# A change to a kernel

A Trainium2 kernel in raw Bass. Each change is traced through the code before it is run; then its result is given, and at the end why.

## The inputs

From the reference program:

~~~python
D_MODEL = 1024
BATCH = 1
SEQ = 128
DEPTH = 2
DEC_BATCH = 1
DEC_SEQ = 1024
PAST_LEN = 128
GRID_W = 64
CHUNK = 64
Q_BLOCK = 128
CONV_W = 3
EPS = 1e-6
GDN_HEADS = 4
GDN_DK = 128
GDN_DV = 128
GDN_WIDTH = GDN_HEADS * GDN_DV
N_HEADS = 8
KV_HEADS = 2
HEAD_DIM = 64
GROUP = N_HEADS // KV_HEADS
ATTN_WIDTH = N_HEADS * HEAD_DIM
KV_WIDTH = KV_HEADS * HEAD_DIM
ATTN_SCALE = HEAD_DIM ** -0.5
ROT_AXIS = HEAD_DIM // 2
ROPE_BASE = 10000.0
SSM_HEADS = 16
SSM_HEAD_DIM = 64
D_INNER = SSM_HEADS * SSM_HEAD_DIM
SSM_GROUPS = 2
SSM_STATE = 128
SSM_XBC = D_INNER + 2 * SSM_GROUPS * SSM_STATE
IN_SPLITS = (3 * GDN_WIDTH, GDN_WIDTH, 2 * GDN_HEADS, 2 * GDN_HEADS,
             ATTN_WIDTH, KV_WIDTH, KV_WIDTH, ATTN_WIDTH,
             SSM_XBC, D_INNER, 2 * SSM_HEADS,
             3 * D_MODEL)
IN_WIDTH = sum(IN_SPLITS)
kernel_name = 'hybrid_gdn_gqa_ssd_prefix_dit_step'
~~~

The reference program's inputs, by name, type and shape:

~~~text
x_prompt: float32 [1, 128, 1024]
x_sample: float32 [1, 1024, 1024]
cache_k: float32 [1, 2, 128, 2, 64]
cache_v: float32 [1, 2, 128, 2, 64]
state_gdn: float32 [1, 2, 2, 4, 128, 128]
state_ssm: float32 [1, 2, 2, 16, 64, 128]
c: float32 [1, 1024]
c_ctx: float32 [1024]
norm_w: float32 [2, 1024]
w_mod: float32 [2, 1024, 3072]
b_mod: float32 [2, 3072]
w_in: float32 [2, 1024, 9008]
gdn_conv_w: float32 [2, 3, 1536]
gdn_a_log: float32 [2, 2, 4]
gdn_dt_bias: float32 [2, 2, 4]
gdn_norm_w: float32 [2, 128]
attn_q_norm: float32 [2, 64]
attn_k_norm: float32 [2, 64]
ssm_conv_w: float32 [2, 3, 1536]
ssm_conv_b: float32 [2, 1536]
ssm_a_log: float32 [2, 2, 16]
ssm_dt_bias: float32 [2, 2, 16]
ssm_d: float32 [2, 16]
ssm_norm_w: float32 [2, 1024]
w_branch_a: float32 [2, 512, 1024]
w_branch_b: float32 [2, 512, 1024]
w_branch_c: float32 [2, 1024, 1024]
w_out: float32 [2, 1024, 1024]
final_norm_w: float32 [1024]
~~~

## The kernel

This version passes the check below. Parts that the changes do not touch are left out, as marked.

~~~python
from contextlib import ExitStack
import numpy as np
import concourse.bass as bass
from concourse import mybir
ALU = mybir.AluOpType
ACT = mybir.ActivationFunctionType
F32 = mybir.dt.float32
F32R = mybir.dt.float32r
AX_X = mybir.AxisListType.X
P = 128
DEPTH = 2
D_MODEL = 1024
KT = D_MODEL // P
SAMPLE = 1024
PROMPT = 128
T = SAMPLE + PROMPT
NT = T // P
NS = SAMPLE // P
# ... lines 19 to 21 left out
SH, SP_, SG, SN = 16, 64, 2, 128
PAST = 128
IN_WIDTH = 9008
GW = 256
THIRD = T // 3
# ... lines 27 to 44 left out
SOLVE = 32
C_ID, C_TRI, C_STRICT, C_ONE, C_NEG = 0, 1, 3, 5, 6
# ... lines 47 to 77 left out
def backbone_kernel(nc, A, O, table, rope_table):
    with ExitStack() as ctx:
# ... lines 80 to 86 left out
        x_d = dram("x_d", [KT, P, T])
# ... lines 88 to 93 left out
        adiag_d = dram("adiag_d", [2, P, SOLVE * SOLVE])
        adiag_p_d = dram("adiag_p_d", [2, 16, SOLVE * SOLVE])
# ... lines 96 to 109 left out
        def place(r, name, shape, dt=F32):
            size = (int(np.prod(shape[1:])) * 4 + 31) // 32 * 32
            assert r[1] + size <= r[2], (name, r, size)
            t = nc.alloc_sbuf_tensor_at(name, shape, dt, offset=r[1])
            r[1] += size
            return t
        def fresh(r):
            return [r[0], r[0], r[2]]
# ... lines 118 to 124 left out
        half_gate = fixed("half_gate", [P, KT, 2])
# ... lines 126 to 147 left out
        WT = region(6 * KT * GW * 4)
        EV = region(229344 - top[0])
# ... lines 150 to 164 left out
        x_sb = place(a, "x_sb", [P, KT, T])
# ... lines 166 to 173 left out
        wide = [place(a, f"wide{n}", [P, T]) for n in range(2)]
# ... lines 175 to 221 left out
        u_raw = place(a, "u_raw", [P, 3, SOLVE * SOLVE])
# ... lines 223 to 272 left out
        a = fresh(EV)
# ... lines 274 to 278 left out
        a = fresh(EV)
        prob = [place(a, f"prob{n}", [P, T]) for n in range(2)]
        prob_t = [place(a, f"prob_t{n}", [P, 9, P]) for n in range(2)]
        a = fresh([ACTV[2] - 12288, 0, ACTV[2]])
# ... lines 283 to 291 stand in the diff
        dec = {}
        at_pre, at_s2 = list(at_dec[0]), [at_dec[0][1] + 1728, at_dec[0][1] + 1728, at_dec[0][2]]
# ... lines 294 to 308 left out
        PSUM = ctx.enter_context(nc.psum_tensor("PSUM", [P, 4096], F32))
        def bank(n, width=512, at=0):
            return PSUM[:, 512 * n + at:512 * n + at + width]
        def acc(b):
            return PSUM[:, 1536 * b:1536 * b + 1536].rearrange("p (c n) -> p c n", n=512)[:, :, 0:THIRD]
        def thirds(x):
            return x.rearrange("p (c n) -> p c n", n=THIRD)
        ident = cst[:, C_ID]
        ones = cst[:, C_ONE]
        block = ctx.enter_context(nc.Block())
        phase_done = sem("phase_done")
        waits_held = sem("waits_held")
        cst_in = sem("cst_in")
        ssm_s_out = sem("ssm_s_out")
        tok_turned = sem("tok_turned")
        first_c = sem("first_c")
# ... lines 325 to 327 left out
        mod_used = sem("mod_used")
# ... lines 329 to 331 left out
        x_in_sb = sem("x_in_sb")
# ... lines 333 to 374 left out
        beta_in = sem("beta_in")
# ... lines 376 to 401 left out
        x_new = sem("x_new")
        tok_in = [sem(f"tok_in{i}") for i in range(2)]
        f_out = [sem(f"f_out{i}") for i in range(2)]
# ... lines 405 to 413 left out
        wide_free = [sem(f"wide_free{i}") for i in range(2)]
        wide_in = [sem(f"wide_in{i}") for i in range(2)]
        x_out = [sem(f"x_out{i}") for i in range(2)]
# ... lines 417 to 435 left out
        def barrier(e, l, k):
            e.sem_inc(waits_held, 1)
            e.drain().then_inc(phase_done, 1)
            e.wait_ge(phase_done, l * 5 * NPH + 5 * (k + 2))
            e.sem_inc(waits_held, 1)
        def arrive(e, l, k):
            e.sem_inc(waits_held, 1)
            e.drain().then_inc(phase_done, 1)
        def first_barrier(e):
            e.drain().then_inc(phase_done, 1)
            e.wait_ge(phase_done, 5)
# ... lines 447 to 468 left out
        def cols(t):
            return slice(t * P, t * P + P) if isinstance(t, int) else bass.ds(t * P, P)
# ... lines 471 to 478 left out
        def blocks_out(e, t, d):
            for c in range(4):
                at = slice(c * SOLVE, (c + 1) * SOLVE)
                src = g_out[t % 2][at, 6 * d].rearrange("p (h t) -> p h t", t=P)[:, :, at]
                dst = adiag_d[d, c * 32 + t * 4:c * 32 + t * 4 + 4] if t < NS else adiag_p_d[d].rearrange("(h c) n -> c h n", c=4)[c]
                e.dma_start(dst.rearrange("h (j i) -> j h i", i=SOLVE), src).then_inc((g_pstored if d else g_stored)[t % 2], 16)
# ... lines 485 to 516 left out
        def split_group(dve, l, n, p, m, kt):
            dve.wait_ge(w_loaded[p], 16 * split_count(l, m) + 16)
            dve.wait_ge(acc_ready[1], l * NG + n + 1)
            dve.tensor_copy(w_hi[p][:, 0:kt], w_raw[p][:, 0:kt])
            dve.drain()
            dve.tensor_tensor(w_lo[p][:, 0:kt], w_raw[p][:, 0:kt], w_hi[p][:, 0:kt].bitcast(F32),
                              ALU.subtract).then_inc(w_ready[p], 1)
        def multiply_group(pe, l, n, p, m, kt, x_hi, x_lo):
            pe.wait_ge(w_ready[p], split_count(l, m) + 2)
            for b in range(2):
                pe.wait_ge(acc_free[b], l * NG + n + 1)
                for c in range(3):
                    lo, hi = c * THIRD, (c + 1) * THIRD
                    dst = bank(3 * b + c, THIRD)
                    for k in range(kt):
# ... lines 532 to 534 left out
                        pe.matmul(dst, wh, x_lo[:, k, lo:hi], start=False, stop=False)
                        last = pe.matmul(dst, wl, x_hi[:, k, lo:hi], start=False, stop=(k == kt - 1))
# ... lines 537 to 544 left out
        def _(sp):
# ... lines 546 to 551 left out
            for t in range(NT):
                if t >= 2:
# ... lines 554 to 569 stand in the diff
                    if kind == "kv_small":
                        load_group(sp, l, 0, base // 2, win[:, :, col:col + GW])
# ... lines 572 to 593 left out
                for c in range(4):
                    at = slice(c * SOLVE, (c + 1) * SOLVE)
                    sp.dma_start(beta_p[at, 0:2], betarow_d[:, 0:NS * GH, at].rearrange("d r j -> r d j")).then_inc(beta_in, 16)
                for d in range(2):
                    sp.dma_start(beta_p[32 * d:32 * d + 16, 2], betarow_d[d, NS * GH:].rearrange("h (c j) -> (h c) j", c=4)).then_inc(beta_in, 16)
                for t in range(NT):
                    g_store(t)
                for p in range(2):
# ... lines 602 to 614 stand in the diff
                        ain_load(i * 2 + (p + 2), p)
                sp.wait_ge(transposed, nth(l, 7, 1, 5))
                ain_load(8, 0)
                sp.wait_ge(transposed, nth(l, 8, 1, 5))
                sp.dma_start(ain[1][:, 0], A["cache_k"][0, l].rearrange("t g d -> t (g d)")).then_inc(x_in_sb, 16)
                sp.dma_start(v_all[:, NT], A["cache_v"][0, l].rearrange("t g d -> t (g d)")).then_inc(x_in_sb, 16)
                sp.wait_ge(qk_done, l * NT + 9)
                sp.dma_start(O["cache_k"][0, l].rearrange("t g d -> t (g d)"), qk[0][:, AH:10].rearrange("p h d -> p (h d)")).then_inc(kv_out, 16)
                sp.dma_start(O["cache_v"][0, l].rearrange("t g d -> t (g d)"), v_all[:, NS]).then_inc(kv_out, 16)
                sp.wait_ge(kv_out, l * 32 + 32)
                barrier(sp, l, 3)
                def zb_load(t):
                    sp.dma_start(z_b[:], proj_d[B_ZB:B_ZB + 4, :, cols(t)].rearrange("k p t -> p k t")).then_inc(zb_in, 16)
                def ob_store(t, p):
                    sp.wait_ge(gated, nth(l, t, 0, 3) + 1)
                    sp.dma_start(obz_d[:, :, cols(t)].rearrange("k p t -> p k t"), o_bz[p][:]).then_inc(ob_out[p], 16)
# ... lines 631 to 640 left out
                for p in range(2):
                    sp.wait_ge(ob_out[p], (l + 1) * (5 - p) * 16)
                    sp.sem_inc(waits_held, 1)
                barrier(sp, l, 4)
                def xin_load(t, p):
                    sp.dma_start(xin[p][:], proj_d[B_XBC:B_XBC + 12, :, cols(t)].rearrange("k p t -> p k t")).then_inc(tile_in[p], 16)
# ... lines 647 to 659 left out
                def ssm_loads(i, p):
                    for d in range(2):
                        t = scan_tile(i, d)
                        sp.dma_start(xs[d][p][:], ssm_tok_d[d][t]).then_inc(scan_in[d][p], 16)
                        sp.dma_start(c_t[d][p][:], proj_d[B_XBC + 10:B_XBC + 12, :, cols(t)].rearrange("k p t -> p k t")).then_inc(scan_in[d][p], 16)
# ... lines 665 to 676 left out
                for d in range(2):
                    sp.wait_ge(ssm_s_out, l * 2 + d + 1)
                    sp.dma_start(O["state_ssm"][0, l, d].rearrange("(b h) p n -> (h p) b n", h=2), s_io[d][:]).then_inc(states_out, 16)
                sp.wait_ge(states_out, l * 64 + 32)
                barrier(sp, l, 6)
                def z_loads(buf, blk, n_blk, k, besides):
                    def load(t, p):
                        sp.dma_start(buf[p][:], proj_d[blk:blk + n_blk, :, cols(t)].rearrange("k p t -> p k t")).then_inc(tile_in[p], 16)
# ... lines 685 to 701 left out
                def branch(base, name, gate, begun=0):
                    for j in range(4):
                        if j >= begun:
                            branch_weights(base, name, j)
                        for b in range(2):
                            sp.wait_ge(wide_free[b], l * 16 + base - G_SSM + j + 1)
                            sp.dma_start(wide[b][:], proj_d[j * 2 + (gate + b)] if gate is not None else x_d[j * 2 + b]).then_inc(wide_in[b], 16)
                branch(G_SSM, "w_branch_c", B_GATE + 16, 2)
                barrier(sp, l, 8)
                def tile_loads(t):
                    for d in range(2):
                        tt = tile_of(t, d)
                        sp.dma_start(g_t[d][t % 2][:], gdn_tile_d[tt, :, 3 * d:3 * d + 4]).then_inc(scan_in[d][t % 2], 16)
                        sp.dma_start(qk_t[d][t % 2][:], proj_d[B_GDN:B_GDN + 8, :, cols(tt)].rearrange("k p t -> p k t")).then_inc(scan_in[d][t % 2], 16)
# ... lines 716 to 735 left out
                for d in range(2):
                    sp.wait_ge(state[d], (l + 1) * 22)
                    sp.dma_start(O["state_gdn"][0, l, d].rearrange("h k v -> k h v"), gd[d]["S"][:]).then_inc(states_out, 16)
# ... lines 739 to 744 left out
                arrive(sp, l, 11)
                branch(G_ATT, "w_branch_b", B_GATE + 8)
                arrive(sp, l, 12)
# ... lines 748 to 763 stand in the diff
        def _(pe):
            pe.sem_inc(acc_ready[1], 2)
            pe.wait_ge(cst_in, 80)
            pe.transpose(bank(7, 24), rows_in[0:24], ident[0:24, 0:24]).then_inc(cond_t, 1)
            for t in range(NT):
                pe.wait_ge(tok_in[t % 2], 16 * (t // 2) + 16)
                if t >= 2:
                    pe.wait_ge(first_c, t - 1)
                for k in range(KT):
                    last = pe.transpose(bank(2 * (t % 2), P, k * P), x_tok[t % 2][:, k * P:(k + 1) * P], ident)
                last.then_inc(tok_turned, 1)
            first_barrier(pe)
# ... lines 776 to 780 left out
            with pe.Fori(0, DEPTH) as l:
                def mod_columns(first, count, dst):
                    pe.wait_ge(mod_row, l * 6 + (first + count) // 4)
                    pe.sem_inc(waits_held, 1)
# ... lines 785 to 787 left out
                for g in range(6):
# ... lines 789 to 794 left out
                    last.then_inc(mod_used, 1)
                    if g == 1:
# ... lines 797 to 801 left out
                        pe.transpose(bank(0, NV), vec_in[0:NV], ident[0:NV, 0:NV]).then_inc(vec_t, 1)
# ... lines 803 to 808 left out
                def decay_products(run):
# ... lines 810 to 830 left out
                    elif run == D_LAST:
                        pe.wait_ge(row_made, l * 2 + 1)
                        pe.sem_inc(waits_held, 1)
# ... lines 834 to 842 left out
                for t in range(NT):
# ... lines 844 to 846 left out
                    for d in range(2):
                        dst = bank(5 + d).rearrange("p (h t) -> p h t", t=P)
# ... lines 849 to 895 left out
                def scores(t, u, h):
# ... lines 897 to 901 left out
                    for col, width, at in spans:
                        dst = PSUM[:, 1536 * s + at:1536 * s + at + width]
# ... lines 904 to 915 left out
                def attn(t, u, key_tiles, first=False):
                    n, nk = l * NT + t, len(key_tiles)
                    for h in range(AH):
# ... lines 919 to 930 left out
                        for j in range(nk):
                            dst = bank(6, P, j * P) if j < 4 else PSUM[:, 1536 * s + j * P:1536 * s + (j + 1) * P]
# ... lines 933 to 955 left out
                def y_products(t, half):
                    n, p = l * NT + t, t % 2
                    pe.wait_ge(sp_w, n * 4 + 2 + 2 * half)
                    for h in range(8 * half, 8 * half + 8):
                        dst = PSUM[:, h * SP_:(h + 1) * SP_]
# ... lines 961 to 963 left out
                def exponents(t, d):
# ... lines 965 to 968 left out
                    for half in range(2):
                        if t or d:
                            pe.wait_ge(sp_e, n * 4 + 2 * d + half - 1)
                        for c in range(2):
                            hs = slice(8 * half + 4 * c, 8 * half + 4 * c + 4)
                            dst = bank(3 + 2 * half + c)
# ... lines 975 to 1017 left out
                for d in range(2):
                    pe.wait_ge(state[d], l * 22 + 11)
                    for b in range(8):
                        last = pe.transpose(PSUM[:, d * 2048 + b * P:d * 2048 + (b + 1) * P], s_ssm[d][:, b * P:(b + 1) * P], ident)
                    last.then_inc(ssm_prod[d], 1)
                barrier(pe, l, 6)
                def y_turn(t):
# ... lines 1025 to 1027 left out
                    for k in range(KT):
                        last = pe.transpose(bank(4 * p, P, k * P), y_acc[:, t, k * P:(k + 1) * P], ident)
                    last.then_inc(transposed, 1)
                def y_total(t):
                    pe.wait_ge(y_summed, l * NT + t + 1)
# ... lines 1033 to 1040 stand in the diff
                barrier(pe, l, 7)
                groups(pe, G_SSM, 4, lambda n, p, m, j: multiply_group(pe, l, n, p, m, 8, b_hi, b_lo))
# ... lines 1043 to 1127 left out
                pe.sem_inc(waits_held, 1)
                groups(pe, G_ATT, 4, lambda n, p, m, j: multiply_group(pe, l, n, p, m, 4, b_hi[:, 4:8], b_lo[:, 4:8]))
                arrive(pe, l, 12)
                def out_part(p, b, ks, first):
                    for c in range(3):
                        lo, hi = c * THIRD, (c + 1) * THIRD
                        dst = bank(3 * b + c, THIRD)
                        for j, kk in enumerate(ks):
# ... lines 1136 to 1138 left out
                            pe.matmul(dst, wh, b_lo[:, kk, lo:hi], start=False, stop=False)
                            last = pe.matmul(dst, wl, b_hi[:, kk, lo:hi], start=False, stop=(not first and j == len(ks) - 1))
                    return last
                early, late = range(0, 4), range(4, KT)
                for j in range(4):
                    n, p = G_OUT + j, j % 2
                    pe.wait_ge(w_ready[p], split_count(l, n // 2) + 2)
                    if j == 0:
                        pe.wait_ge(m_lo, l * KT + 4)
                        pe.sem_inc(waits_held, 1)
# ... lines 1149 to 1153 left out
                    if j == 0:
                        pe.wait_ge(m_lo, l * KT + KT)
                        pe.sem_inc(waits_held, 1)
                        for b in range(2):
# ... lines 1158 to 1168 stand in the diff
            act.wait_ge(cond_t, 1)
# ... lines 1170 to 1178 stand in the diff
                                 (V_SNORM, "ssm_norm_w"), (V_GNORM, "gdn_norm_w")):
                    src = A[name][l].rearrange("(k p) -> k p", p=P)
# ... lines 1181 to 1185 left out
                    act.dma_start(rows[:, at:at + src.shape[0]], src.partition_broadcast(P)).then_inc(vec_loaded, 16)
                act.dma_start(rows[:, 80:96], A["ssm_d"][l].partition_broadcast(P)).then_inc(vec_loaded, 16)
# ... lines 1188 to 1194 stand in the diff
                    act.activation(wide[k % 2][:] if k else tmp[:], x_sb[:, k], ACT.Square).then_inc(n_sq, 1)
                def mod_out(g):
                    act.wait_ge(mod_used, l * 6 + g + 1)
                    act.activation(mod_rows[0:2, g * 512:(g + 1) * 512], bank(6 + g % 2)[0:2], ACT.Copy).then_inc(mod_row, 1)
                for g in range(3):
                    mod_out(g)
                def rows_out(u):
                    act.wait_ge(n_bc, u + 1)
                    act.activation(thirds(row_bc[:]), acc(1), ACT.Copy).then_inc(n_row, 1)
                rows_out(l * 2)
                mod_out(3)
                for k in range(KT):
# ... lines 1207 to 1209 left out
                    for c, (lo, hi) in enumerate(((0, SAMPLE), (SAMPLE, T))):
                        last = act.activation(h_hi[:, k, lo:hi], wide[k % 2][:, lo:hi], ACT.Identity, bias=mod[:, k, c:c + 1])
                    last.then_inc(n_h, 1)
                act.wait_ge(vec_loaded, l * (22 * 16) + 22 * 16)
# ... lines 1214 to 1219 stand in the diff
                        act.activation(dec["e_abs"][:], dec["neg"][:], ACT.Exp)
                        act.activation(dec["e_low"][:], dec["low"][:], ACT.Exp).then_inc(decay_exp, 1)
                    elif run == D_ROWS:
# ... lines 1223 to 1227 left out
                        act.activation(row_sb[:], bank(6, 2 * P)[0:72].rearrange("p (s n) -> p s n", n=P), ACT.Copy)
                        act.activation(beta_sb[:], bank(6, 2 * P, 2 * P)[0:36].rearrange("p (d n) -> p d n", n=P), ACT.Copy)
                        act.activation(ssm_rows[:, 0:4], bank(7).rearrange("p (c n) -> p c n", n=P), ACT.Copy).then_inc(row_made, 1)
                    elif run == D_LAST:
                        act.wait_ge(decay_prod, l * 4 + 4)
                        act.activation(ssm_rows[0:64, 4], bank(6, P)[0:64], ACT.Copy).then_inc(row_made, 1)
                base, stored, conv, th = G_PROJ, 0, 0, 0
                for run, (kind, pairs, col, _) in enumerate(PROJ_RUNS):
                    def body(n, p, m, j, kind=kind, st=stored, cv=conv, tq=th):
                        for b in range(2):
                            act.wait_ge(acc_ready[b], acc_done(l, n, b))
                            if kind.startswith("conv"):
                                act.activation(thirds(conv_in[b][:, 1:1 + 2 * THIRD]), acc(b)[:, 0:2], ACT.Copy)
                                act.activation(conv_in[b][:, 1 + 2 * THIRD:1 + SAMPLE], acc(b)[:, 2, 0:THIRD - PROMPT], ACT.Copy)
                                act.activation(conv_in[b][:, SAMPLE + 2:T + 2], acc(b)[:, 2, THIRD - PROMPT:THIRD], ACT.Copy).then_inc(acc_free[b], 1)
# ... lines 1243 to 1245 left out
                            elif kind == "kv_small" and j == 1:
                                act.activation(thirds(wide[b][0:32]), acc(b)[0:32], ACT.Copy).then_inc(acc_free[b], 1)
                            else:
                                act.wait_ge(leave_free[b], l * 35 + j + (st + 1))
                                if kind == "silu":
                                    act.activation(thirds(leave[b][:, 0:T]), acc(b), ACT.Tanh, scale=0.5).then_inc(th_ready[b], 1)
                                else:
                                    f, sc = (ACT.Tanh, 0.5) if kind == "tanh" else (ACT.Copy, 1.0)
                                    act.activation(thirds(leave[b][:, 0:T]), acc(b), f, scale=sc).then_inc(leave_ready[b], 1)
# ... lines 1255 to 1272 left out
                def gin_load(t):
                    act.dma_start(gin[t % 2][:], proj_d[B_GDN:B_GDN + 12, :, cols(t)].rearrange("k p t -> p k t")).then_inc(tile_in[t % 2], 16)
                gin_load(0)
                gin_load(1)
                for t in range(NT):
# ... lines 1278 to 1290 left out
                    act.activation(g_sq[:], PSUM[:, 0:1024].rearrange("p (h d) -> p h d", d=GD), ACT.Square).then_inc(squared, 1)
# ... lines 1292 to 1295 left out
                def square_head(t):
# ... lines 1297 to 1299 left out
                    act.activation(v_all[:, t], turned_heads(p)[:, 640:768], ACT.Copy).then_inc(a_v, 1)
                def high_parts(t):
                    p = t % 2
                    if t < NT:
                        act.wait_ge(qk_done, l * NT + t + 1)
# ... lines 1305 to 1311 stand in the diff
                def stack_out(t):
                    act.wait_ge(a_st, l * (NT + 1) + t + 1)
                    if t < NT:
                        act.activation(q_stack[:, t], PSUM[:, 1024:2048].rearrange("p (h t) -> p h t", t=P), ACT.Copy)
                    act.activation(k_hi[:, :, cols(t)], bank(4)[:, 0:256].rearrange("p (g t) -> p g t", t=P), ACT.Copy)
                    act.activation(k_lo[:, :, cols(t)], bank(4)[:, 256:512].rearrange("p (g t) -> p g t", t=P), ACT.Copy).then_inc(a_q, 1)
# ... lines 1318 to 1330 left out
                def flip_inverse(i):
# ... lines 1332 to 1334 left out
                    act.activation(xy_out[rs, s, x].rearrange("p (j i) -> p j i", i=SOLVE), flip, ACT.Copy).then_inc(xy_done, 1)
                def attn(t, u, nk):
                    n, ns = l * NT + t, l * NS + t
                    width = nk * P
                    for h in range(AH):
# ... lines 1340 to 1347 left out
                        if nk > 1:
                            act.wait_ge(at_t[1], ns * AH + h + 1)
                            act.activation(prob_t[s][:, 4:9], PSUM[:, 1536 * s + 512:1536 * s + T].rearrange("p (j t) -> p j t", t=P), ACT.Copy).then_inc(at_c[1], 1)
# ... lines 1351 to 1355 left out
                for t in range(NT):
# ... lines 1357 to 1360 left out
                    act.activation(xt[p][:], PSUM[:, 0:1280], ACT.Copy).then_inc(out_ready, 1)
# ... lines 1362 to 1375 left out
                for d in range(2):
                    act.wait_ge(ssm_prod[d], l * 20 + 1)
                    act.activation(s_ssm[d][:], PSUM[:, d * 2048:d * 2048 + 1024], ACT.Copy).then_inc(state[d], 1)
                for d in range(2):
                    act.wait_ge(ssm_prod[d], l * 20 + 20)
                    act.activation(s_io[d][:], PSUM[:, d * 2048:d * 2048 + 1024].rearrange("p (b n) -> p b n", n=P), ACT.Copy).then_inc(ssm_s_out, 1)
# ... lines 1382 to 1388 left out
                def y_high(t):
                    act.wait_ge(scaled, nth(l, t, 2, 4) + 1)
                    act.activation(b_hi[:, :, cols(t)], yzw[t % 2][:], ACT.Copy).then_inc(hi_made, 1)
# ... lines 1392 to 1425 left out
                for t in range(NT):
                    for d in range(2):
                        act.wait_ge(g_mm[d], made(l, t, "YR"))
                        act.activation(gd[d]["V"][:].rearrange("p h t -> p (h t)"), bank(4 * d + 1), ACT.Copy).then_inc(g_v[d], 1)
# ... lines 1430 to 1436 left out
                def gdn_post(t, p, i):
# ... lines 1438 to 1441 left out
                    act.activation(b_hi[:, 0:4, cols(t)], o_z[:], ACT.Copy).then_inc(hi_made, 1)
# ... lines 1443 to 1446 left out
                for k in range(4):
                    act.activation(b_hi[:, 4 + k], ob_raw[:, k], ACT.Copy).then_inc(ob_hi, 1)
                arrive(act, l, 11)
                arrive(act, l, 12)
                for k in range(KT):
# ... lines 1452 to 1454 left out
                    act.activation(b_hi[:, k], merged[:, k], ACT.Copy).then_inc(m_hi, 1)
                barrier(act, l, 13)
# ... lines 1457 to 1463 stand in the diff
                               accum_out=stat[:, 16 + t:17 + t]).then_inc(n_sq, 1)
        @block.gpsimd
        def _(pool):
            for b in range(2):
                pool.sem_inc(leave_free[b], 1)
                pool.sem_inc(wide_free[b], 1)
            pool.memset(minus_half[:], -0.5)
            pool.memset(plus_half[:], 0.5)
# ... lines 1472 to 1487 stand in the diff
                    at = SAMPLE + 1 if kind.startswith("conv") else SAMPLE
                    def body(n, p, m, j, at=at, blk=blk, st=stored):
                        for b in range(2):
                            pool.wait_ge(leave_ready[b], l * 35 + j + (st + 1))
                            pool.sem_inc(waits_held, 1)
                            pool.dma_start(proj_d[j * 2 + (blk + b), :, 0:SAMPLE], leave[b][:, 0:SAMPLE]).then_inc(leave_out[b], 16)
                            pool.dma_start(proj_d[j * 2 + (blk + b), :, SAMPLE:T], leave[b][:, at:at + PROMPT]).then_inc(leave_out[b], 16)
                            pool.wait_ge(leave_out[b], (l * 35 + j + (st + 1)) * 32)
                            pool.sem_inc(leave_free[b], 1)
# ... lines 1497 to 1504 left out
                pool.tensor_tensor(own[:], ident[:, 0:4], ident[:, 4:8], ALU.add)
# ... lines 1506 to 1512 left out
                pool.sem_inc(g_clear, 1)
# ... lines 1514 to 1517 left out
                def row_load(t):
                    p = t % 2
                    if t >= 2:
                        pool.wait_ge(gp_d, l * NT + t - 1)
                        pool.sem_inc(waits_held, 1)
                    pool.dma_start(g_row[p][8:10], cumrow_d[t].rearrange("d (s h) n -> s d (h n)", s=2)).then_inc(gr_in[p], 16)
                    pool.dma_start(g_col[p][0:8], cumrow_d[t].rearrange("d r n -> r d n")).then_inc(gr_in[p], 16)
                def blocks_ready(t):
                    pool.wait_ge(gp_kk, l * NT + t + 1)
                    pool.sem_inc(waits_held, 1)
# ... lines 1528 to 1542 left out
                def sine_part(t):
                    p = t % 2
                    pool.wait_ge(scaled, nth(l, t, 1, 4) + 1)
                    qk5 = qk[p][:].rearrange("p h (a s f) -> p h a s f", a=2, s=2)
                    t5 = qk_s[p][:].rearrange("p h (a s f) -> p h a s f", a=2, s=2)
                    for s in range(2):
                        sin = rope[:, t, 1].rearrange("p (a s f) -> p a s f", a=2, s=2)[:, :, s]
                        last = pool.tensor_tensor(t5[:, :, :, s], qk5[:, :, :, 1 - s], sin.unsqueeze(1).broadcast_to([P, 10, 2, 16]), ALU.mult)
# ... lines 1551 to 1559 stand in the diff
                        pool.wait_ge(at_s, (l * NT + t - 1) * AH)
                        pool.sem_inc(waits_held, 1)
# ... lines 1562 to 1564 left out
                pool.tensor_tensor(head_of[:], ident[:, 0:SH], ident[:, SH:32], ALU.add)
# ... lines 1566 to 1572 left out
                set_queries(NS, 0)
                barrier(pool, l, 4)
                for t in range(NT):
                    for d in range(2):
                        if t:
                            pool.wait_ge(sp_d, (l * NT + t) * 4 - 2 + 2 * d)
                            pool.sem_inc(waits_held, 1)
# ... lines 1580 to 1582 left out
                def ssm_step(t, p, i):
                    for d in range(2):
                        tt = t if isinstance(t, int) or d == 0 else (NS - 1) - t
                        pool.wait_ge(state[d], l * 22 + (10 if isinstance(t, int) else t + 1))
                        pool.sem_inc(waits_held, 1)
# ... lines 1588 to 1605 left out
                for t in range(7):
                    for d in range(2):
                        pool.wait_ge(g_mm[d], made(l, t, "T6"))
                        pool.sem_inc(waits_held, 1)
# ... lines 1610 to 1614 left out
                    pool.tensor_tensor(stat[:, 8:12], stat[:, 0:4], minus_half[:, 0:4], ALU.pow).then_inc(inv_rms, 1)
                tiles(pool, gdn_post)
# ... lines 1617 to 1629 stand in the diff
                pool.tensor_tensor(r_tok[:, t:t + 1], stat[:, 25:26], minus_half[:, 0:1], ALU.pow).then_inc(n_r, 1)
        @block.vector
        def _(dve):
            for b in range(2):
                dve.sem_inc(w_ready[b], 1)
                dve.sem_inc(acc_free[b], 1)
# ... lines 1636 to 1639 left out
            first_barrier(dve)
            def diagonals(u):
                dve.wait_ge(n_r, u + 1)
                for t in range(NT):
                    last = dve.tensor_scalar(r_diag[:, t], ident, r_tok[:, t:t + 1], None, ALU.mult)
                last.then_inc(n_diag, 1)
            with dve.Fori(0, DEPTH) as l:
                for k in range(1, KT):
                    dve.drain()
                    dve.wait_ge(n_sq, l * KT + k + 1)
                    dve.tensor_tensor(tmp[:], tmp[:], wide[k % 2][:], ALU.add).then_inc(n_add, 1)
# ... lines 1651 to 1666 left out
                def scale_block(k):
                    for c, (lo, hi) in enumerate(((0, SAMPLE), (SAMPLE, T))):
                        last = dve.scalar_tensor_tensor(wide[k % 2][:, lo:hi], x_sb[:, k, lo:hi], gain[:, k, c:c + 1], row_bc[:, lo:hi], ALU.mult, ALU.mult)
                    last.then_inc(n_t, 1)
                scale_block(0)
                for k in range(KT):
# ... lines 1673 to 1678 left out
                    for c, (lo, hi) in enumerate(((0, SAMPLE), (SAMPLE, T))):
                        dve.scalar_tensor_tensor(h_lo[:, k, lo:hi], wide[k % 2][:, lo:hi], mod[:, k, c:c + 1], h_hi[:, k, lo:hi].bitcast(F32), ALU.add, ALU.subtract)
                dve.wait_ge(mod_col, l * 2 + 2)
                modulation(16, 8, 2)
                dve.drain()
# ... lines 1684 to 1695 stand in the diff
                        dve.wait_ge(decay_prod, l * 4 + 1)
# ... lines 1697 to 1819 left out
                def head_sums(t):
                    p = t % 2
                    dve.wait_ge(squared, nth(l, t, 1, 4) + 1)
                    dve.tensor_reduce(q_ss[p][:], a_sq[p][:], AX_X, ALU.add)
                    dve.drain()
                    dve.tensor_scalar(q_ss[p][:], q_ss[p][:], 1.0 / AD, EPS, ALU.mult, ALU.add).then_inc(sums_made, 1)
# ... lines 1826 to 1849 left out
                head_sums(0)
                for t in range(NT + 1):
# ... lines 1852 to 1861 stand in the diff
                barrier(dve, l, 3)
                def head_max(t, u, h):
                    nk = 1 if isinstance(t, int) and t == NS else 9
                    dve.wait_ge(at_s, (l * NT + t) * AH + h + 1)
                    dve.tensor_reduce(row_max[:, u, h:h + 1], PSUM[:, 1536 * (h % 2):1536 * (h % 2) + nk * P], AX_X, ALU.max, negate=True).then_inc(at_m, 1)
# ... lines 1867 to 1871 left out
                def solve_begin():
                    dve.wait_ge(beta_in, l * 160 + 160)
                    dve.tensor_scalar(bk2_p[:], u_raw[:, :, 0:SOLVE * SOLVE:SOLVE + 1], EPS, None, ALU.add)
# ... lines 1875 to 1888 left out
                def solve_slot(i):
                    if i < 4:
# ... lines 1891 to 1893 left out
                        dst = u_sol[rs, s].rearrange("p (i j) -> p j i" if d else "p (j i) -> p j i", i=SOLVE)
# ... lines 1895 to 1969 left out
                def ssm_step(t, p, i):
# ... lines 1971 to 1974 left out
                    for d in range(2):
                        tt = t if isinstance(t, int) or d == 0 else (NS - 1) - t
                        dve.wait_ge(ssm_prod[d], l * 20 + t * 2 + 2)
                        dve.sem_inc(waits_held, 1)
# ... lines 1979 to 1981 left out
                        dve.sem_inc(waits_held, 1)
                        dve.wait_ge(ssm_side[d], n + 1)
                        dve.tensor_tensor(s_ssm[d][:], s_kept[d][:], PSUM[:, 2048 * d + 1024:2048 * d + 2048], ALU.add).then_inc(state[d], 1)
# ... lines 1985 to 1988 left out
                def gate_y(t):
# ... lines 1990 to 1995 left out
                    dve.tensor_tensor(yz[p][:], PSUM[:, 2048 * p:2048 * p + 1024].rearrange("p (k t) -> p k t", t=P), z_c[p][:], ALU.mult).then_inc(gated, 1)
# ... lines 1997 to 2001 left out
                def y_low(t):
                    dve.wait_ge(hi_made, nth(l, t, 0, 2) + 1)
                    dve.tensor_tensor(b_lo[:, :, cols(t)], yzw[t % 2][:], b_hi[:, :, cols(t)].bitcast(F32), ALU.subtract).then_inc(lo_made, 1)
# ... lines 2005 to 2016 left out
                def branch(base, kt, merge, lead=None, begun=None):
                    if begun:
                        begun()
                    else:
                        for j in range(2):
                            split_group(dve, l, base + j, j, base // 2, kt)
                    for j in range(4):
# ... lines 2024 to 2029 left out
                        if j < 2:
                            split_group(dve, l, n + 2, p, base // 2 + 1, kt)
                        if j == 2 and lead:
                            lead()
                def merge_first(blk, b):
                    dve.tensor_tensor(thirds(tmp[:]), acc(b), thirds(row_bc[:]), ALU.mult)
                    dve.drain().then_inc(acc_free[b], 1)
                    dve.scalar_tensor_tensor(merged[:, blk], wide[b][:], 1.0, tmp[:], ALU.add, ALU.mult).then_inc(wide_free[b], 1)
                def merge_more(blk, b):
                    dve.scalar_tensor_tensor(thirds(tmp[:]), thirds(wide[b][:]), 1.0, acc(b), ALU.add, ALU.mult)
# ... lines 2040 to 2050 stand in the diff
                for d in range(2):
                    dve.memset(gd[d]["XY"][0][:], 0.0)
# ... lines 2053 to 2055 left out
                for d in range(2):
                    dve.wait_ge(state_in[d], l * 32 + 32)
                    dve.sem_inc(waits_held, 1)
                    dve.drain().then_inc(state[d], 1)
                for t in range(NT):
                    n, p = l * NT + t, t % 2
                    if t == NS:
# ... lines 2063 to 2069 left out
                            last = dve.scalar_tensor_tensor(g["R"][:, h], bank(4 * d + 3, P, h * P), neg_e[:, d, tt, h:h + 1],
                                                            g_t[d][p][:, slot_of(d, K_V), h * P:(h + 1) * P], ALU.mult, ALU.add)
# ... lines 2072 to 2107 left out
                def gdn_post(t, p, i):
# ... lines 2109 to 2117 left out
                    dve.tensor_tensor(b_lo[:, 0:4, cols(t)], o_z[:], b_hi[:, 0:4, cols(t)].bitcast(F32), ALU.subtract).then_inc(lo_made, 1)
# ... lines 2119 to 2180 left out
~~~

## The check

Each version is built for the chip and then run in the instruction-level simulator with its race detector on. The run must end, and the outputs must be finite and agree with the reference within bounds. A version can fail by a data race, a semaphore race, a deadlock, NaN or inf, wrong values, a read of memory that it has not written, or a refusal by the build. The simulator fills memory that was never written with NaN and refuses most reads of bytes that still belong to an earlier tile.

## Change 1, to the kernel above

~~~diff
--- before.py
+++ after.py
@@ -283,9 +283,8 @@
         mod_rows = place(a, "mod_rows", [P, 3 * D_MODEL])
         a = fresh(WT)
         w_mod = [place(a, f"w_mod{n}", [P, KT, 2 * GW]) for n in range(3)]
-        a = fresh(WT)
+        a = fresh(EV)
         x_tok = [place(a, f"x_tok{n}", [P, D_MODEL]) for n in range(2)]
-        x_blk = [place(a, f"x_blk{n}", [P, KT, P]) for n in range(2)]
         f_gain = place(a, "f_gain", [P, D_MODEL])
         rows_wide = place(a, "rows_wide", [P, D_MODEL])
         rows_in = place(a, "rows_in", [P, P])
@@ -554,16 +553,15 @@
                     sp.wait_ge(tok_turned, t - 1)
                 src = xsm[t * P:(t + 1) * P] if t < NS else A["x_prompt"].rearrange("b t d -> (b t) d")
                 sp.dma_start(x_tok[t % 2][:], src).then_inc(tok_in[t % 2], 16)
-            first_barrier(sp)
+            sp.drain().then_inc(phase_done, 1)
             with sp.Fori(0, DEPTH) as l:
-                for k in range(KT):
-                    sp.dma_start(x_sb[:, k], x_d[k]).then_inc(x_in_sb, 16)
                 wm = A["w_mod"][l].rearrange("(k p) n -> p k n", p=P)
                 for g in range(6):
                     if g >= 3:
                         sp.wait_ge(mod_used, l * 6 + g - 2)
                     sp.dma_start(w_mod[g % 3][:], wm[:, :, g * 2 * GW:(g + 1) * 2 * GW]).then_inc(mod_in[g % 3], 16)
-                barrier(sp, l, 0)
+                sp.wait_ge(mod_used, l * 6 + 4)
+                arrive(sp, l, 0)
                 win = A["w_in"][l].rearrange("(k p) n -> p k n", p=P)
                 base = G_PROJ
                 for run, (kind, pairs, col, _) in enumerate(PROJ_RUNS):
@@ -602,13 +600,13 @@
                     sp.wait_ge(g_stored[p], (l + 1) * (5 - p) * 5 * 16)
                     sp.wait_ge(g_pstored[p], (l + 1) * (5 - p) * 4 * 16)
                 barrier(sp, l, 2)
-                for d in range(2):
-                    sp.dma_start(u_raw[:, d], adiag_d[d]).then_inc(beta_in, 16)
-                    sp.dma_start(u_raw[32 * d:32 * d + 16, 2], adiag_p_d[d]).then_inc(beta_in, 16)
                 def ain_load(t, p):
                     sp.dma_start(ain[p][:], proj_d[B_ATT:B_ATT + 6, :, cols(t)].rearrange("k p t -> p k t")).then_inc(tile_in[p], 16)
                 ain_load(0, 0)
                 ain_load(1, 1)
+                for d in range(2):
+                    sp.dma_start(u_raw[:, d], adiag_d[d]).then_inc(beta_in, 16)
+                    sp.dma_start(u_raw[32 * d:32 * d + 16, 2], adiag_p_d[d]).then_inc(beta_in, 16)
                 with sp.Fori(0, 3) as i:
                     for p in range(2):
                         sp.wait_ge(transposed, nth(l, i * 2, 1, 5) + (p + 1))
@@ -748,16 +746,10 @@
                 branch(G_OUT, "w_out", None)
                 barrier(sp, l, 13)
             sp.dma_start(f_gain[:], A["final_norm_w"].partition_broadcast(P)).then_inc(cst_in, 16)
-            for t in range(NT + 2):
-                if t < NT:
-                    if t >= 2:
-                        sp.wait_ge(tok_turned, NT + t - 1)
-                    sp.dma_start(x_blk[t % 2][:], x_d[:, :, cols(t)].rearrange("k p t -> p k t")).then_inc(tok_in[t % 2], 16)
-                if t >= 2:
-                    sp.wait_ge(x_new, DEPTH * KT + t - 1)
-                    u = t - 2
-                    dst = O["y_sample"].rearrange("b t d -> (b t) d")[u * P:(u + 1) * P] if u < NS else O["y_prompt"].rearrange("b t d -> (b t) d")
-                    sp.dma_start(dst, x_tok[u % 2][:]).then_inc(f_out[u % 2], 16)
+            for t in range(NT):
+                sp.wait_ge(x_new, t + 1)
+                dst = O["y_sample"].rearrange("b t d -> (b t) d")[t * P:(t + 1) * P] if t < NS else O["y_prompt"].rearrange("b t d -> (b t) d")
+                sp.dma_start(dst, x_tok[t % 2][:]).then_inc(f_out[t % 2], 16)
             sp.wait_ge(f_out[0], 80)
             sp.wait_ge(f_out[1], 64)
         @block.tensor
@@ -1033,8 +1025,9 @@
                     pe.matmul(bank(2, 1, t), y_ss[t % 2][:], ones[:, 0:1], start=True, stop=True).then_inc(sums_made, 1)
                 for t in range(NT):
                     y_turn(t)
-                    if t:
-                        y_total(t - 1)
+                    if t >= 2:
+                        y_total(t - 2)
+                y_total(NT - 2)
                 y_total(NT - 1)
                 pe.sem_inc(waits_held, 1)
                 sums_to_rows(l * 2 + 1)
@@ -1158,11 +1151,10 @@
                             out_part(p, b, late, False).then_inc(acc_ready[b], 1)
                 barrier(pe, l, 13)
             for t in range(NT):
-                pe.wait_ge(tok_in[t % 2], 16 * ((5 - t % 2) + t // 2 + 1))
                 if t >= 2:
-                    pe.wait_ge(x_new, DEPTH * KT + t - 1)
+                    pe.wait_ge(x_new, t - 1)
                 for k in range(KT):
-                    last = pe.transpose(bank(2 * (t % 2), P, k * P), x_blk[t % 2][:, k], ident)
+                    last = pe.transpose(bank(2 * (t % 2), P, k * P), x_sb[:, k, cols(t)], ident)
                 last.then_inc(tok_turned, 1)
         @block.scalar
         def _(act):
@@ -1170,9 +1162,7 @@
             act.activation(stat[:, 0:24], bank(7, 24), ACT.Tanh, scale=0.5).then_inc(cond_t, 1)
             for t in range(NT):
                 act.wait_ge(tok_turned, t + 1)
-                if t >= 2:
-                    act.wait_ge(x_out[t % 2], 16 * (t // 2))
-                act.activation(x_blk[t % 2][:], PSUM[:, 1024 * (t % 2):1024 * (t % 2) + 1024].rearrange("p (k t) -> p k t", t=P), ACT.Copy).then_inc(first_c, 1)
+                act.activation(x_sb[:, :, cols(t)], PSUM[:, 1024 * (t % 2):1024 * (t % 2) + 1024].rearrange("p (k t) -> p k t", t=P), ACT.Copy).then_inc(first_c, 1)
             first_barrier(act)
             with act.Fori(0, DEPTH) as l:
                 for at, name in ((V_NORM, "norm_w"), (V_BMOD, "b_mod"), (V_SBIAS, "ssm_conv_b"),
@@ -1188,7 +1178,6 @@
                 for at, name, heads in ((0, "attn_q_norm", AH), (AH, "attn_k_norm", KVH)):
                     for h in range(heads):
                         act.dma_start(qk_gain[:, at + h], A[name][l].partition_broadcast(P)).then_inc(vec_loaded, 16)
-                act.wait_ge(x_in_sb, l * 160 + 128)
                 for k in range(KT):
                     if k >= 3:
                         act.wait_ge(n_add, l * (KT - 1) + k - 2)
@@ -1214,6 +1203,9 @@
                 act.activation(coef[:, :, 0:4], rows[:, 0:8].rearrange("p (d h) -> p d h", d=2), ACT.Exp)
                 act.activation(coef[:, :, 4:20], rows[:, 8:40].rearrange("p (d h) -> p d h", d=2), ACT.Exp).then_inc(n_h, 1)
                 barrier(act, l, 0)
+                for b in range(2):
+                    act.wait_ge(x_out[b], l * 64 + 64)
+                    act.sem_inc(waits_held, 1)
                 def decay_copies(run):
                     if run == D_TERMS:
                         act.wait_ge(decay_term, l * 3 + 1)
@@ -1305,7 +1297,7 @@
                         act.activation(q_hl[p][:, :, 0:AD], qk[p][:, 0:AH], ACT.Copy)
                         src = qk[p][:, AH:10]
                     else:
-                        act.wait_ge(x_in_sb, l * 160 + 160)
+                        act.wait_ge(x_in_sb, l * 32 + 32)
                         src = ain[1][:, 0].rearrange("p (g d) -> p g d", d=AD)
                     dst = k_hh[p][:].rearrange("p g (c d) -> p g c d", c=2)
                     act.activation(dst, src.unsqueeze(2).broadcast_to([P, KVH, 2, AD]), ACT.Copy).then_inc(a_hi, 1)
@@ -1457,7 +1449,7 @@
             for t in range(NT):
                 act.wait_ge(tok_turned, NT + t + 1)
                 if t >= 2:
-                    act.wait_ge(x_new, DEPTH * KT + t - 1)
+                    act.wait_ge(x_new, t - 1)
                 if t:
                     act.wait_ge(n_sq, DEPTH * KT + t)
                 act.activation(rows_wide[:], PSUM[:, 1024 * (t % 2):1024 * (t % 2) + 1024], ACT.Square,
@@ -1472,16 +1464,14 @@
             pool.wait_ge(cst_in, 80)
             pool.tensor_copy(ident_r[:], ident)
             pool.tensor_copy(far_r[:], cst[:, C_NEG:C_NEG + 2])
-            for t in range(NT):
-                pool.wait_ge(first_c, t + 1)
-                pool.sem_inc(waits_held, 1)
-                pool.dma_start(x_d[:, :, cols(t)].rearrange("k p t -> p k t"), x_blk[t % 2][:]).then_inc(x_out[t % 2], 16)
-            pool.wait_ge(x_out[0], 80)
-            pool.wait_ge(x_out[1], 64)
             first_barrier(pool)
             with pool.Fori(0, DEPTH) as l:
                 pool.wait_ge(n_ms, l * 2 + 1)
                 pool.tensor_tensor(r_tok[:], stat[:, 0:NT], minus_half[:, 0:NT], ALU.pow).then_inc(n_r, 1)
+                pool.wait_ge(mod_used, l * 6 + 6)
+                pool.sem_inc(waits_held, 1)
+                for k in range(KT):
+                    pool.dma_start(x_d[k], x_sb[:, k]).then_inc(x_out[k % 2], 16)
                 barrier(pool, l, 0)
                 base, stored = G_PROJ, 0
                 for kind, pairs, col, blk in PROJ_RUNS:
@@ -1551,9 +1541,9 @@
                     last.then_inc(a_sin, 1)
                 inverse_rms(0)
                 for t in range(NT):
-                    sine_part(t)
                     if t + 1 < NT:
                         inverse_rms(t + 1)
+                    sine_part(t)
                 barrier(pool, l, 3)
                 def set_queries(t, u, wait=True):
                     if wait:
@@ -1617,13 +1607,6 @@
                 barrier(pool, l, 10)
                 arrive(pool, l, 11)
                 arrive(pool, l, 12)
-                for blk in range(KT):
-                    b = blk % 2
-                    pool.wait_ge(x_new, l * KT + blk + 1)
-                    pool.sem_inc(waits_held, 1)
-                    pool.dma_start(x_d[blk], wide[b][:]).then_inc(x_out[b], 16)
-                    pool.wait_ge(x_out[b], 16 * (5 - b) + l * 64 + 16 * (blk // 2) + 16)
-                    pool.sem_inc(wide_free[b], 1)
                 barrier(pool, l, 13)
             for t in range(NT):
                 pool.wait_ge(n_ms, DEPTH * 2 + t + 1)
@@ -1684,12 +1667,16 @@
                 dve.tensor_scalar(half_gate[:], mod[:, 16:24], 0.5, None, ALU.mult)
                 dve.wait_ge(n_h, l * (KT + 1) + KT + 1)
                 dve.tensor_scalar(coef[:], coef[:], -1.0, None, ALU.mult)
+                dve.wait_ge(mod_used, l * 6 + 6)
+                split_group(dve, l, 0, 0, 0, KT)
                 barrier(dve, l, 0)
+                split_group(dve, l, 1, 1, 0, KT)
+                for b in range(2):
+                    dve.wait_ge(x_out[b], l * 64 + 64)
+                    dve.sem_inc(waits_held, 1)
                 for b in range(2):
                     for c in (0, SAMPLE + 1, T + 2):
                         dve.memset(conv_in[b][:, c:c + 1], 0.0)
-                split_group(dve, l, 0, 0, 0, KT)
-                split_group(dve, l, 1, 1, 0, KT)
                 D = {k: v[:] for k, v in dec.items()}
                 def decay_values(run):
                     if run == D_TURN:
@@ -1852,10 +1839,10 @@
                     dve.drain()
                     if t:
                         rotate(t - 1)
+                    if t + 1 < NT:
+                        head_sums(t + 1)
                     if t < NT:
                         scale_heads(t)
-                    if t + 1 < NT:
-                        head_sums(t + 1)
                     if t:
                         low_parts(t - 1)
                 low_parts(NT)
@@ -2040,11 +2027,11 @@
                     dve.drain().then_inc(acc_free[b], 1)
                     dve.tensor_tensor(merged[:, blk], merged[:, blk], tmp[:], ALU.add).then_inc(wide_free[b], 1)
                 def merge_out(blk, b):
-                    w = thirds(wide[b][:])
-                    dve.scalar_tensor_tensor(w[:, 0:2], acc(b)[:, 0:2], half_gate[:, blk, 0:1], w[:, 0:2], ALU.mult, ALU.add)
+                    w, x = thirds(wide[b][:]), thirds(x_sb[:, blk])
+                    dve.scalar_tensor_tensor(x[:, 0:2], acc(b)[:, 0:2], half_gate[:, blk, 0:1], w[:, 0:2], ALU.mult, ALU.add)
                     for c, (lo, hi) in enumerate(((0, THIRD - PROMPT), (THIRD - PROMPT, THIRD))):
-                        last = dve.scalar_tensor_tensor(w[:, 2, lo:hi], acc(b)[:, 2, lo:hi], half_gate[:, blk, c:c + 1], w[:, 2, lo:hi], ALU.mult, ALU.add)
-                    last.then_inc(x_new, 1)
+                        last = dve.scalar_tensor_tensor(x[:, 2, lo:hi], acc(b)[:, 2, lo:hi], half_gate[:, blk, c:c + 1], w[:, 2, lo:hi], ALU.mult, ALU.add)
+                    last.then_inc(wide_free[b], 1)
                     dve.drain().then_inc(acc_free[b], 1)
                 branch(G_SSM, 8, merge_first, begun=lambda: split_group(dve, l, G_SSM + 1, 1, G_SSM // 2, KT))
                 barrier(dve, l, 8)
~~~

### Trace

1. Hunks in order.
   - `x_tok`, `f_gain`, `rows_wide`, `rows_in` move from WT to EV; `x_blk` goes.
   - SP: `first_barrier` becomes an increment without a wait, the `x_sb` loads go, and barrier 0 becomes `mod_used >= l*6+4` plus `arrive`.
   - SP: `u_raw` loads follow the first two `ain_load` calls.
   - SP tail: no `x_blk` loads; `x_new` counts from 0.
   - PE: `y_total` lags `y_turn` by two; the tail transposes `x_sb`.
   - ACT: the prologue writes `x_sb`; the `x_in_sb` wait goes or becomes `l*32+32`; `x_out` waits follow barrier 0.
   - Pool: prologue and per-layer stores go; eight `x_d` stores come before barrier 0; `inverse_rms(t+1)` precedes `sine_part(t)`.
   - DVE: `split_group` 0 goes before barrier 0, `x_out` waits come before the `conv_in` memsets, `head_sums(t+1)` precedes `scale_heads(t)`, and `merge_out` writes `x_sb` and increments `wide_free`.

2. WT with SP running ahead. WT is `6 * KT * GW * 4` = 49152 bytes. `w_mod` is three tiles of 8*512*4 = 16384, exactly full. The prologue tiles have left WT, so early `w_mod` loads cannot hit `x_tok`; the old placement would have collided. SP's g = 3, 4, 5 wait for `mod_used` 1, 2, 3, then 4. At 4, g = 3 has finished with `w_mod[0]`. If the six 8192-byte slots begin with the two `w_raw` tiles, both lie in `w_mod[0]` (placement left out). DVE waits for `mod_used >= l*6+6` before writing `w_hi` and `w_lo`, so all `w_mod` readers are done. Closed as far as the lines show.

3. Can `split_group(0)` before barrier 0 hang? It waits for `w_loaded[0]`, which comes from SP after `arrive`, not after barrier 0, and for `acc_ready[1] >= l*NG+1`, which `pe.sem_inc(acc_ready[1], 2)` starts at 2 for l = 0. PE's six `mod_used` increments come before its barrier. Nothing in that chain needs DVE's arrival.

4. Can SP's arrival at phase 1 count toward others' phase 0? Phase 0 of l = 0 needs 10. SP gives 1 in the prologue and 1 in `arrive`. A third needs the later weight loads, which need later splits; the second split, `split_group(dve, l, 1, 1, 0, KT)`, follows DVE's barrier 0. So the threshold is already met by real arrivals. For the first threshold of 5, SP's second increment needs `mod_used` 4, which PE gives only after passing 5. No early release.

5. `x_sb` contents. Layer 0: ACT writes `x_sb[:, :, cols(t)]` for t = 0..8, 9*128 = 1152 columns, all of T, and drains in `first_barrier`; Pool also waits there. Layer 1: DVE's `merge_out` writes all eight blocks and `barrier(dve, l, 13)` precedes Pool's stores and ACT's Square. Eight stores split 4 and 4, so each `x_out[b]` gains 64 per layer: 64, 128. Waits are `l*64+64`, the full count, so sharing a semaphore by four DMAs is harmless; the Trainium skill's DMA page warns that intermediate counts say nothing about which bytes landed.

6. Does `x_d` become stale or race? Pool stores it before `branch(G_OUT, ..., None)` reads `x_d[j*2+b]`; ACT and DVE wait for `x_out` and then pass several barriers with SP. Layer 1's stores follow layer 0's reads, since DVE consumed each `wide[b]` before barrier 13. The stored value is the layer's input, which is the residual that `merge_out` adds. Ordered both ways.

7. Who overwrites `x_sb` while it is being stored? ACT's and DVE's writes after barrier 0 follow their `x_out` waits; before them DVE does only splits in WT. Pool's store of `leave` waits for `leave_ready`. SP's lines 572 to 593 are left out; the printed SP work here is weight loads.

8. `merge_out` counts. `wide_free[b]` starts at 1 and gains 4 in each of four branches, 16 per layer, matching `l * 16 + base - G_SSM + j + 1`. The increment sits on the last instruction that reads `wide[b]`. One PSUM input, one SBUF input and an SBUF output are legal on VectorE. `merged` is no longer needed then: `b_lo` is complete at `m_lo >= l*KT+KT` before any late part. Whether `x_sb` shares bytes with `b_hi` or `b_lo`, which PE still reads at j = 1..3, depends on lines left out.

9. Does the EV move overlap `x_sb`? EV's new list is 8192 + 4096 + 4096 + 512 = 16896 bytes. In the prologue ACT writes `x_sb` while SP fills `x_tok`; in the tail PE reads `x_sb` while the output rows land in `x_tok`. The base of `x_sb` is left out, so an overlap is neither shown nor excluded. For later EV users, PE has read every `x_tok` tile and `rows_in` before its `first_barrier`.

10. `x_in_sb`: two cache loads per layer give 32; `l*32+32` is 32, then 64. `x_new` now has only the tail's increments, and every printed tail wait drops `DEPTH*KT`. PE at t = 2 waits for 1, at t = 8 for 7; SP waits 1 to 9. ACT still expects `tok_turned` NT+t+1, and both PE loops increment nine times.

11. Attention norms. DVE trip 0: `head_sums(1)`, `scale_heads(0)`. Pool: `inverse_rms(0)`, `inverse_rms(1)`, `sine_part(0)`. `inverse_rms(1)` needs `head_sums(1)`, which does not need `sine_part(0)`. Middle t = 4: `rotate(3)` needs `sine_part(3)`, which follows `inverse_rms(4)`, fed by `head_sums(4)` in trip 3. No cycle. Can `head_sums(t+1)` destroy scales for t? `q_ss[p]` alternates, and `scale_heads(t-1)` came earlier with a drain between the sums. The output of `inverse_rms` is left out; only a single buffer would break it. Trip 8 skips the sums.

12. `y_total` lag: t = 2 gives total 0, t = 8 gives total 6, then 7 and 8, nine in all. `y_turn` writes banks 0-1 or 4-5, totals bank 2. `y_ss[t%2]` has two slots, so a writer for t needs total t-2, issued right after `y_turn(t)`, whose transposes do not depend on that total in printed lines. The `u_raw` reorder leaves ten `beta_in` DMAs, 160.

13. Weighing: no printed line gives a failure, and removed waits have replacements. The riskiest access is Pool's reading of `x_sb` while phase 1 begins, closed by the `x_out[b] >= l*64+64` waits on ACT and DVE. The remaining doubt is the unseen placement of `x_sb` against EV and against `b_hi` and `b_lo`. The forecast is a pass.

Verdict before the run: it passes the check (chance of passing: 69 in 100).

### Result

The version failed with a data race.

~~~text
RaceCondition: Single-core race (core 0)
READ(conv_in0_90) without proper synchronization with prior op WRITE(conv_in0_90) which is DVE instruction #65, but this READ is only synchronized with DVE instructions through #62.
Prior Instruction I-15293 : DVE Memset out=[dt.float32@conv_in0_90_set+1025:[[1156, 128], [1, 1]]] mode=Const constant=0 
Current Instruction I-15310 : DVE TensorScalarPtr out=[dt.float32@conv_out0_92_set:[[1156, 128], [1, 1153]]] in=[dt.float32@conv_in0_90_set+1:[[1156, 128], [1, 1153]], dt.float32@half_vec_53_set:R[DVE_tmp_15317][[125, 128], [1, 1]], 0] op0=AluOpType.mult reverse0=False op1=AluOpType.add reverse1=False apply_transpose=False is_tensor_scalar_addr=False is_scalar_tensor_tensor=False is_tensor_tensor_scan=False negate_second_output=False 
~~~

## Trying a fix

The message names two DVE instructions. Memset #65 writes column 1025 (`SAMPLE + 1`) of `conv_in0`; the multiply-add `TensorScalarPtr` I-15310 reads 1153 columns from column 1, so through 1153, including 1025. It is synchronized with DVE only through #62. Program order on one engine does not supply the missing completion. Before the change, the two `split_group` calls followed the memsets, and the `dve.drain()` inside each happened to finish them. The change moves both calls ahead of the memsets; the `x_out` waits between say nothing of later memsets. It is enough for a repair to finish all six memsets, in both buffers, before any convolution tap. A drain right after their loop does that. Moving `split_group` 1 back would also serve, but would undo its earlier place.

~~~diff
--- before.py
+++ after.py
@@ -1678,4 +1678,5 @@
                     for c in (0, SAMPLE + 1, T + 2):
                         dve.memset(conv_in[b][:, c:c + 1], 0.0)
+                dve.drain()
                 D = {k: v[:] for k, v in dec.items()}
                 def decay_values(run):
~~~

The drain stands outside both loops, so it covers columns 0, 1025 and 1154 of both buffers before the projection starts. It changes no count and no space, and it waits only for earlier DVE work, so it cannot form a cycle. In the moved norm code, `head_sums` still drains between `rotate` and `low_parts`, and each trip opens with a drain. The remaining risk is a later hidden fault, likeliest where `merge_out` writes `x_sb`, whose placement is left out. Chance of passing: 77 in 100.

The patched version passed the check.

The run confirms that one `dve.drain()` after the memset loop cures the fault; the patched version was not run on a chip. The early `split_group` calls stay, and no part of the change is given up. The forecast's "`head_sums` still drains between `rotate` and `low_parts`" fails on trips 8 and 9, which skip `head_sums` before and after the change. No other place to mend shows in the printed lines.

## Why change 1 failed

The rule, from the Trainium skill's Vector engine page: program order on DVE does not make a same-engine read-after-write safe. Before the change the two weight-splitting calls after the memsets, each with a drain inside, finished the zeros before the convolution read them.

On a chip (not run) harm is unlikely. The Vector page measured that one intervening DVE op removed the stale read, and four memsets follow this one. That is a measurement, not a guarantee.

The trace in hindsight. The forecast was wrong. No step visited the memset's later reader. Step 1 noted `split_group` 0 moving before barrier 0 and the `x_out` waits before the memsets, but not that `split_group(dve, l, 1, 1, 0, KT)` also moved ahead of them. Step 3 examined the move only for a hang, and step 7 only for overwriting of `x_sb`. Both missed the side effect of the `dve.drain()` inside the calls.

Step 13's "removed waits have replacements" does not hold for that order: nothing printed replaced it. The printed ACT copies skip column 1025, so the zero there must come from DVE's memset; that DVE is also its reader appears only in the message. The convolution's own lines are left out, so certainty was not available, but the lost protection was. The recounted totals in steps 2, 5, 8 and 9 stand.

To carry over. When a helper containing a `drain()` is moved on VectorE, list the earlier writes on that engine that its drain used to close, and find what now orders each before its later reader.
